# A change to a kernel

A Trainium2 kernel in raw Bass. Each change is traced through the code before it is run; then its result is given, and at the end why.

## The inputs

From the reference program:

~~~python
D_MODEL = 1024
BATCH = 1
SEQ = 512
DEPTH = 2
N_MIXERS = 2
N_A = (DEPTH + 1) // 2
N_B = DEPTH // 2
EPS = 1e-6
M_HEADS = 8
M_DV = D_MODEL // M_HEADS
M_DK = M_DV // 2
M_CHUNK = 128
GATE_CAP = 15.0
A_IN = 2 * M_HEADS * M_DK + 2 * D_MODEL + 2 * M_HEADS
G_CHUNK = 128
G_FFN = 4 * D_MODEL
G_HALF = G_FFN // 2
G_GROUP = 128
G_GROUPS = G_HALF // G_GROUP
FFN_HIDDEN = 4 * D_MODEL
DEPTH_2 = 1
Q_BLOCK = 128
H_A = 8
QK_NOPE = 128
QK_ROPE = 64
V_DIM = 128
Q_LORA = 256
KV_LORA = 128
ROPE_THETA = 10000.0
H_B = 16
KV_B = 4
GROUP = H_B // KV_B
HD_B = 64
WINDOW = 128
NUM_BUCKETS = 32
MAX_DISTANCE = 128
D_FF = 2816
CONV_W = 3
W_IN_SIZES = (Q_LORA, KV_LORA + QK_ROPE, H_B * HD_B, KV_B * HD_B, KV_B * HD_B, D_MODEL, D_MODEL)
W_IN_COLS = sum(W_IN_SIZES)
W_IN_SPLITS = tuple(int(s) for s in np.cumsum(W_IN_SIZES)[:-1])
_drawn_inputs = setup_inputs
def setup_inputs(seed=0):
    out = dict(first_inputs(seed))
    for name, value in second_inputs(seed + 1).items():
        if name != "x":
            out[name + "_2"] = value
    return out
def setup_inputs(seed=0):
    import zlib
    import numpy as np
    out = dict(_drawn_inputs(seed))
    spreads = {}
    factors = {'b_b_in': 7.853,
     'b_ln_g': 3.307,
     'b_ln_b': 8.0,
     'norm1_g_2': 5.248,
     'q_a_norm_g_2': 8.0,
     'kv_a_norm_g_2': 8.0,
     'sinks_2': 8.0,
     'conv_b_2': 19.99,
     'norm2_g_2': 7.882}
    for name, (base, spread) in spreads.items():
        noise = np.random.default_rng([zlib.crc32(name.encode()), seed]).standard_normal(out[name].shape)
        drawn = base * np.exp(spread * noise) if base else spread * noise
        out[name] = __import__('jax').numpy.asarray(drawn.astype(out[name].dtype))
    for name, factor in factors.items():
        out[name] = (out[name] * factor).astype(out[name].dtype)
    return out
~~~

## The kernel

This version passes the check below. Parts that the changes do not touch are left out, as marked.

~~~python
import math
from contextlib import ExitStack
import numpy as np
import concourse.bass as bass
from concourse import mybir
F32 = mybir.dt.float32
F32R = mybir.dt.float32r
I32 = mybir.dt.int32
ALU = mybir.AluOpType
ACT = mybir.ActivationFunctionType
AX = mybir.AxisListType.X
P = 128
S = 512
D = 1024
KB = D // P
NC = S // P
EPS = 1e-6
HID = 4 * D
HEADS = 8
# ... lines 20 to 23 left out
QL, KVL, ROPE = 256, 128, 64
WH, WKV, WD, SPAN = 16, 4, 64, 384
W_IN2 = QL + KVL + ROPE + WH * WD + 2 * WKV * WD + 2 * D
DFF = 2816
FB = DFF // P
TILE = 2048
# ... lines 30 to 34 left out
COL, at = {}, 0
for rows in ROWS:
    for name, n in rows:
        COL.setdefault(name, at)
# ... lines 39 to 45 stand in the diff
for name, tiles, blocks in PHASES:
    T0[name], N0[name] = t, n
    t, n = t + tiles, n + tiles * blocks
TOTAL_Q = n // 4
NORMS = [("x0", 8), ("q_lat", 2), ("kv_lat", 1), ("fin", 1)]
NI = {name: i for i, (name, _) in enumerate(NORMS)}
SQ0 = {name: sum(k for _, k in NORMS[:i]) for i, (name, _) in enumerate(NORMS)}
BOUNDS = {"a_out": 0, "ffn0": 1, "b_out": 2, "ffn1": 3, "out2": 4}
G0 = {"ffn0": 0, "ffn1": HID // P}
GHI0 = {"ffn0": 4, "ffn1": HID // P + 8}
PAIRS = {name: 4 * i for i, name in enumerate(["a_out last", "ffn0 first", "ffn0 last", "b_out last", "ffn1 first",
                                               "ffn1 last", "in2 first", "out2 last"])}
NEXT = {"a_out": "ffn0", "ffn0": "b_in", "b_out": "ffn1", "ffn1": "in2", "out2": "conv"}
HALF = S // 2
ADA_HEAD = 8
# ... lines 61 to 66 stand in the diff
PI_IN = float(np.nextafter(np.float32(math.pi), np.float32(0)))
def program(nc, A, out):
    ctx = ExitStack()
    with ctx:
# ... lines 71 to 75 left out
        region.at = base
# ... lines 77 to 80 left out
        def at(name, reg, shape, dt=F32, off=0):
            return nc.alloc_sbuf_tensor_at(name, shape, dt, offset=place[reg] + off)
# ... lines 83 to 90 left out
        def sem(name):
            if name not in sems:
                sems[name] = ctx.enter_context(nc.semaphore(name))
            return sems[name]
        X = at("x_res", "X", [P, KB, S])
        h_hi = at("h_hi", "H", [P, KB, S], F32R)
        h_lo = at("h_lo", "H", [P, KB, S], F32R, 16384)
        g_hi = at("g_hi", "G", [P, KB, S], F32R)
        g_lo = at("g_lo", "G", [P, KB, S], F32R, 16384)
        Y = at("y_acc", "Y", [P, KB, S])
        raw = [at(f"raw{i}", "RAW", [P, TILE], F32, i * 8192) for i in range(2)]
        w_hi = [at(f"w_hi{i}", "WHI", [P, TILE], F32R, i * 8192) for i in range(2)]
        w_lo = [at(f"w_lo{i}", "WLO", [P, TILE], F32R, i * 8192) for i in range(2)]
        ada_raw = at("ada_raw", "AD", [P, KB, 256])
        T = [at(f"tmp{i}", "T", [P, S], F32, i * 2048) for i in range(4)]
# ... lines 106 to 117 left out
        V = sm("vcols", [P, NCOL])
# ... lines 119 to 127 left out
        bank = [ctx.enter_context(nc.psum_tensor(f"bank{i}", [P, S], F32)) for i in range(8)]
# ... lines 129 to 182 left out
        qb = at("qb", "G", [P, KB, S])
        kb = at("kb", "G", [P, 2, S], F32, 16384)
        vb = at("vb", "G", [P, NC, 256], F32, 20480)
        qlat = at("qlat", "G", [P, 2, S], F32, 24576)
        ckv = at("ckv", "G", [P, 1, S], F32, 28672)
        krope = at("krope", "G", [P, 1, S], F32, 30720)
        qlat_lo = at("qlat_lo", "G", [P, 2, S], F32R, 24576)
        ckv_lo = at("ckv_lo", "G", [P, 1, S], F32R, 28672)
        qlat_hi = at("qlat_hi", "T", [P, 2, S], F32R)
# ... lines 192 to 200 stand in the diff
        sin = at("sin", "C", [P, S], F32, 2048)
        rt = [at(f"rope_tmp{i}", "S2", [P, S], F32, i * 2048) for i in range(2)]
        pos_i = at("pos_i", "Y", [P, S], I32)
        pos_f = at("pos_f", "Y", [P, S], F32, 2048)
# ... lines 205 to 208 left out
        w_bias = [at(f"w_bias{i}", "AD", [P, SPAN], F32, i * 2048) for i in range(2)]
        pt = rt + [at(f"probs_t{i}", "C", [P, S], F32, i * 2048) for i in range(2)]
        wa_p = at("wa_p", "Y", [P, 8, S])
# ... lines 212 to 214 left out
        def by_part(ap):
            x = ap[:, 0:1536].rearrange("p (k h d) -> p k h d", k=2, h=4)
            return x[:, :, :, 0:P], x[:, :, :, P:P + ROPE]
        def parts(ap):
            x = ap[:, 0:1536].rearrange("p (k n) -> p k n", k=2)
            return (x[:, :, 0:4 * P].rearrange("p k (h d) -> p k h d", h=4),
                    x[:, :, 4 * P:768].rearrange("p k (h d) -> p k h d", h=4))
        def r3(slot, kc=KB):
            return raw[slot][:, 0:kc * 256].rearrange("p (k n) -> p k n", k=kc)
        def cols(w, c0, n):
            return w.rearrange("(k p) n -> p k n", p=P)[:, :, bass.ds(c0, n)]
# ... lines 226 to 228 left out
        def f32(ap):
            return ap.bitcast(F32)
        @block.sync
        def _(sp):
            sp.dma_start(cst[:], A["cst"]).then_inc(sem("cst_in"), 16)
# ... lines 234 to 245 left out
            for a in range(ADA_HEAD):
                sp.dma_start(ada_head[a][:], cols(A["ada_w"][0], a * 256, 256)).then_inc(sem(f"ada_head{a // 2}"), 16)
            def tile_in(slot, dst, src, t):
                if t is not None:
                    sp.wait_ge(sem("split_done"), t - 1)
                sp.dma_start(dst, src).then_inc(sem(f"tile_in{slot}"), 16)
# ... lines 252 to 259 left out
            for i in range(2):
                sp.dma_start(gw_raw[:, :, 32 * i:32 * i + 8], cols(w, A_IN - 16 + 8 * i, 8)).then_inc(sem("gates_in"), 16)
# ... lines 262 to 264 left out
            def n_tiles(w, t0, n, c0=0):
                def body(i):
                    for s in range(2):
                        tile_in(s, r3(s), cols(w, (2 * i + s) * 256 + c0, 256), t0 + 2 * i + s)
                loop(sp, n // 2, body)
# ... lines 270 to 280 left out
            sp.dma_start(relb[:], A["rel_bias_2"]).then_inc(sem("t5_in"), 16)
            sp.dma_start(onehot[:], A["onehot"]).then_inc(sem("t5_in"), 16)
            sp.dma_start(bandm[:], A["bandm"]).then_inc(sem("t5_in"), 16)
# ... lines 284 to 286 left out
            sp.dma_start(bin_bc[:], row_bc(A["b_b_in"][:, 2 * D:4 * D])).then_inc(sem("bin_in"), 16)
# ... lines 288 to 291 left out
            sp.dma_start(lng_bc[:], row_bc(A["b_ln_g"])).then_inc(sem("sgu_in"), 16)
            sp.dma_start(lnb_bc[:], row_bc(A["b_ln_b"])).then_inc(sem("sgu_in"), 16)
            sp.dma_start(ws_raw[:], A["b_ws"][0].rearrange("g t s -> t g s")).then_inc(sem("sgu_in"), 16)
            n_tiles(A["b_w_in"][0], T0["b_in"] + 8, 8)
            sp.wait_ge(sem("ln_scaled"), NC)
            sp.dma_start(bs_bc[:].rearrange("p g t -> p (g t)"), row_bc(A["b_bs"])).then_inc(sem("bs_in"), 16)
            w2 = A["b_w_out"][0].rearrange("(g r) n -> r g n", r=D)
            for g in range(2):
                for j in range(4):
                    tile_in(j % 2, r3(j % 2), cols(w2[:, g, :], j * 256, 256), T0["b_out"] + 4 * g + j)
            ffn(1, T0["ffn1"])
            w, t0 = A["w_in_2"][0], T0["in2"]
            tile_in(0, r3(0), cols(w, 0, 256), t0)
            tile_in(1, r3(1)[:, :, 0:192], cols(w, QL, 192), t0 + 1)
            for half in range(2):
# ... lines 307 to 332 stand in the diff
                def ups(i, b0=b0, t0=t0):
                    for s in range(2):
                        tile_in(s, r3(s), cols(A["w_up_2"][0], 256 * i + b0 * P + s * DFF, 256), t0 + 2 * i + s)
                loop(sp, nb // 2, ups)
                t0 += nb
                for j in range(4):
                    src = down[:, b0:b0 + nb, j * 256:j * 256 + 256]
                    tile_in(j % 2, r3(j % 2, nb), src, t0 + j)
# ... lines 341 to 347 left out
        def _(pe):
            def evacuated(bk, q):
                pe.wait_ge(sem(f"evac{bk}"), q + 1)
            def tile(t, s, q, hi, lo, kc=KB, tok=False, ready=None):
                pe.wait_ge(sem("split_done"), t + 1)
                wh = w_hi[s][:, 0:kc * 256].rearrange("p (k n) -> p k n", k=kc)
                wl = w_lo[s][:, 0:kc * 256].rearrange("p (k n) -> p k n", k=kc)
                for b in range(2):
                    evacuated(2 * s + b, q)
                    for half in range(2 if tok else 1):
                        for k in range(kc):
                            if b == 0 and half == 0:
                                for which, n in ready or []:
                                    pe.wait_ge(which, n + k + 1)
                            if tok:
                                c = 2 * b + half
                                ab = [(hi[:, k, c * P:c * P + P], wh[:, k]), (hi[:, k, c * P:c * P + P], wl[:, k]),
                                      (lo[:, k, c * P:c * P + P], wh[:, k])]
                                o = bank[2 * s + b][:, half * 256:half * 256 + 256]
                            else:
                                bs = slice(b * P, b * P + P)
                                ab = [(wh[:, k, bs], hi[:, k]), (wh[:, k, bs], lo[:, k]), (wl[:, k, bs], hi[:, k])]
                                o = bank[2 * s + b][:]
                            for j, (x, y) in enumerate(ab):
                                mm = pe.matmul(o, x, y, start=(k == 0 and j == 0), stop=(k == kc - 1 and j == 2))
                    mm.then_inc(sem("block_done"), 1)
# ... lines 374 to 421 left out
            def pair(t, q, hi, lo, ready=None, between=None, within=None):
                for half in range(2):
                    hs = slice(half * HALF, half * HALF + HALF)
                    for m in range(4):
                        s, b = m // 2, m % 2
                        if half == 0:
                            pe.wait_ge(sem("split_done"), t + s + 1)
                            evacuated(m, q)
                        wh, wl = (w[s][:, 0:KB * 256].rearrange("p (k n) -> p k n", k=KB) for w in (w_hi, w_lo))
# ... lines 431 to 440 left out
                        mm.then_inc(sem("block_done" if half else "half_done"), 1)
# ... lines 442 to 602 left out
            for i in range(6):
                for s in range(2):
                    tile(2 * i + s, s, i, h_hi, h_lo, tok=i in (2, 3), ready=[(sem("h_ready"), 0)] if i == s == 0 else None)
# ... lines 606 to 614 left out
            pe.matmul(bank[6][0:WH, :], relb[:], onehot[:], start=True, stop=True).then_inc(sem("t5_mm"), 1)
# ... lines 616 to 641 left out
            for half in range(2):
                for s in range(2):
                    m = 2 * s + half
                    if half == 0:
                        pe.wait_ge(sem("split_done"), t0 + s + 1)
                    evacuated(m, q0)
                    wh, wl = (w[s][:].rearrange("p (k n) -> p k n", k=KB) for w in (w_hi, w_lo))
# ... lines 649 to 661 left out
                    mm.then_inc(sem("block_done"), 1)
# ... lines 663 to 684 left out
            t0, q0 = T0["b_out"], N0["b_out"] // 4
            for i in range(6):
                first = i < 4
                tile(t0 + i, i % 2, q0 + i // 2, h_hi if first else g_hi, h_lo if first else g_lo,
                     ready=[(sem("sgu_split"), 0 if first else 8)] if i in (0, 4) else None)
            boundary("b_out", t0 + 6, q0 + 3, g_hi, g_lo)
# ... lines 691 to 712 stand in the diff
                pe.wait_ge(sem("split_done"), t + 1)
                pe.wait_ge(sem("lat_split"), ready)
                for triples, kc in jobs:
                    evacuated(n % 4, n // 4)
                    for k in range(kc):
                        for j, (x, y) in enumerate(triples(k)):
                            mm = pe.matmul(bank[n % 4][:], x, y, start=(k == 0 and j == 0),
                                           stop=(k == kc - 1 and j == 2))
                    mm.then_inc(sem("block_done"), 1)
                    n += 1
            for i in range(2):
                wh, wl = (w[i][:, 0:1536].rearrange("p (k n) -> p k n", k=2) for w in (w_hi, w_lo))
# ... lines 725 to 727 left out
            for i in range(2):
                wh, wl = (w[i][:, 0:1024].rearrange("p (h d) -> p h d", h=4) for w in (w_hi, w_lo))
# ... lines 730 to 760 left out
            def la_pv(u):
                h, c = u // NC, u % NC
                pe.wait_ge(sem("att_pt"), u + 1)
                if c == 0 and h >= 2:
                    pe.wait_ge(sem("la_o"), h - 1)
# ... lines 766 to 769 left out
            units = HEADS * NC
            for u in range(units + LA_LAG + 2):
                if u < units:
# ... lines 773 to 775 left out
                if LA_LAG <= u < units + LA_LAG:
                    turn(0, u - LA_LAG, T[(u - LA_LAG) % 4], NC)
            def wa_span(c):
# ... lines 779 to 792 stand in the diff
                pe.wait_ge(sem("att_pt"), WA0 + u + 1)
                if c == 0 and h >= 4 and h % 2 == 0:
                    pe.wait_ge(sem("wa_o"), h // 2 - 1)
                r0 = 64 * (h % 2)
                kv, ks = h // 4, wa_span(c)
                for i, k in enumerate(ks):
# ... lines 799 to 804 stand in the diff
            for u in range(units + WA_LAG + 2):
                if u < units:
# ... lines 807 to 815 stand in the diff
            boundary("out2", t0 + 2, q0 + 1, h_hi, h_lo)
            def result_turn(b):
                o = bank[4 + b % 4 if b < 7 else 4]
# ... lines 819 to 825 left out
            for b0, nb in CONV:
                def ups(i, t0=t0, q0=q0, b0=b0):
                    for s in range(2):
                        tile(t0 + 2 * i + s, s, q0 + i, h_hi, h_lo, ready=h_halves("out2") if s == 0 and b0 == 0 else None)
                loop(pe, nb // 2, ups)
                t0, q0 = t0 + nb, q0 + nb // 2
                for j in range(4):
# ... lines 833 to 835 left out
                    tile(t0 + j, j % 2, q0 + j // 2, g_hi, g_lo, kc=nb, ready=[(sem("conv_g"), b0 + 2)] if j == 0 else None)
# ... lines 837 to 843 left out
        def _(act):
            def done(s, b, q):
                act.wait_ge(sem("block_done"), 4 * q + 2 * s + b + 1)
            def w_split(u, s, n):
                act.wait_ge(sem(f"tile_in{s}"), 16 * (u + 2))
                act.wait_ge(sem("block_done"), n)
                act.activation(w_hi[s][:], raw[s][:], ACT.Copy).then_inc(sem("hi_done"), 1)
            def step_end(u, s, q):
                w_split(u, s, 4 * q + 2 * s + 2)
            def ada_in(a, layer, piece):
                act.wait_ge(sem("ada_summed"), a)
                act.dma_start(ada_raw[:], cols(A["ada_w"][layer], piece * 256, 256)).then_inc(sem("ada_in"), 16)
# ... lines 856 to 868 left out
            def boundary(name, u, q, y, shift):
# ... lines 870 to 872 left out
                def rs_out(half, n):
                    act.wait_ge(sem(f"rs_ready{half}"), n + 1)
                    act.activation(rs_sb[:, hs[half]], bank[4 * half][:, 0:HALF], ACT.Copy).then_inc(sem(f"rs_out{half}"), 1)
# ... lines 876 to 921 left out
            for b in range(KB):
                act.wait_ge(sem("x_turned"), b + 1)
                act.activation(X[:, b], bank[b % 4][:], ACT.Copy).then_inc(sem("x_copied"), 1)
# ... lines 925 to 930 left out
            for s in range(2):
                act.wait_ge(sem(f"tile_in{s}"), 16)
                act.activation(w_hi[s][:], raw[s][:], ACT.Copy).then_inc(sem("hi_done"), 1)
            ada_in(ADA_HEAD, 0, ADA_HEAD)
            h_split(0)
            def a_in(i, kind, i0):
                for s in range(2):
                    q = i + i0
                    for b in range(2):
# ... lines 940 to 952 left out
                        x.then_inc(sem(f"evac{2 * s + b}"), 1)
# ... lines 954 to 956 left out
            def gate_step(t):
                if t == 0:
                    act.wait_ge(sem("gates_in"), 64)
                    act.activation(gw_hi[:], gw_raw[:], ACT.Copy).then_inc(sem("gw_hi"), 1)
                if 4 <= t < 8:
                    act.wait_ge(sem("k_turned"), t - 3)
                    act.activation(k_tok[:, t - 4], bank[6][:], ACT.Copy).then_inc(sem("k_tok"), 1)
# ... lines 964 to 988 left out
            for c in range(-1, NC):
# ... lines 990 to 995 left out
                for hg in range(2 if c >= 0 else 0):
                    act.wait_ge(sem("m_gated"), 2 * c + hg + 1)
                    act.activation(h_hi[:, hg:8:2, c * P:c * P + P],
                                   T[2 + hg][:].rearrange("p (h t) -> p h t", h=4), ACT.Copy).then_inc(sem("m_hi"), 1)
# ... lines 1000 to 1008 left out
            act.dma_start(t5_dram, bandm[:].unsqueeze(1).broadcast_to([WH, P, 512])).then_inc(sem("t5_out"), 16)
            def ffn(name, ada, shift):
                u0, q0 = T0[name] // 2, N0[name] // 4
                def hidden(m, j, ready, hs=slice(0, S), out_of=None, evac=True):
# ... lines 1013 to 1015 left out
                    if evac:
                        r.then_inc(sem(f"evac{m}"), 1)
# ... lines 1018 to 1020 left out
                    act.activation(g_hi[:, 2 * j + m % 2, hs], t, ACT.Copy).then_inc(sem("ffn_ghi"), 1)
                def group(g, ada=ada, last=False, first=False):
                    if first:
                        for half in range(2):
                            for m in range(4):
                                ready = ((sem("block_done"), 4 * q0 + m + 1) if half
# ... lines 1027 to 1030 left out
                    for j in range(2 if first else 0, 6 if last else 8):
# ... lines 1032 to 1034 left out
                        if j < 4:
                            for b in range(2):
                                act.wait_ge(sem("ffn_g"), G0[name] + 8 * g + 2 * j + b + 1)
                                hidden(2 * s + b, j, (sem("block_done"), 4 * q + 2 * s + b + 1))
# ... lines 1039 to 1048 left out
            def v_gelu(i, s, b):
                m = 2 * s + b
                act.wait_ge(sem(f"evac{m}"), q0 + i + 2)
# ... lines 1052 to 1063 left out
            def b_in_u(i):
                for s in range(2):
                    for b in range(2):
                        m = 2 * s + b
                        done(s, b, q0 + 4 + i)
                        act.activation(u_T[:, bass.ds(4 * i + m, 1), :].rearrange("p a n -> p (a n)"), bank[m][:],
                                       ACT.Gelu, bias=V[:, bass.ds(COL["b_b_in"] + 4 * i + m, 1)])\
                           .then_inc(sem(f"evac{m}"), 1)
                    step_end(u0 + 4 + i, s, q0 + 4 + i)
            loop(act, 4, b_in_u)
            for g in range(NSGU):
# ... lines 1075 to 1077 left out
                act.activation((h_hi if g < 8 else g_hi)[:, g % 8], u_T[:, g], ACT.Copy).then_inc(sem("sgu_hi"), 1)
# ... lines 1079 to 1086 left out
            for i in range(4):
                for s in range(2 if i else 0):
                    for b in range(2):
                        done(s, b, q0 + i)
                        m = 2 * s + b
                        src, scale = bank[m][:], 1.0
                        if i < 3:
                            dst, scale = qb[:, 4 * (i - 1) + m], WD ** -0.5
                        elif s == 0:
                            dst = kb[:, m]
# ... lines 1097 to 1103 stand in the diff
                        for m in range(4):
                            if half:
                                done(m // 2, m % 2, q0)
                            else:
                                act.wait_ge(sem("half_done"), PAIRS["in2 first"] + m + 1)
                            rows = slice(0, 64 if m == 3 else P)
                            dst = [qlat[:, 0], qlat[:, 1], ckv[:, 0], krope[0:64, 0]][m]
                            x = act.activation(dst[:, hs], bank[4 * half + m][rows, hs], ACT.Copy)
                            if half:
                                x.then_inc(sem(f"evac{m}"), 1)
                            if half and m % 2:
                                step_end(u0, m // 2, q0)
# ... lines 1116 to 1144 stand in the diff
            n, u0 = N0["low"], T0["low"] // 2
            for t, blocks in enumerate(LOW):
                for j in range(blocks):
                    act.wait_ge(sem("block_done"), n + 1)
                    if t < 2:
                        dst = qn[:, 4 * t + j] if j < 4 else qr[:, 2 * t + j - 4]
# ... lines 1151 to 1154 left out
                    act.activation(dst, bank[n % 4][:], ACT.Copy).then_inc(sem(f"evac{n % 4}"), 1)
                    n += 1
                w_split(u0 + t // 2, t % 2, n)
            scale = (P + ROPE) ** -0.5
            def turned_out(base, v, n):
# ... lines 1160 to 1162 left out
                act.activation(pt[v % 4][:, 0:n], bank[2 + v % 2][:, 0:n], ACT.Copy).then_inc(sem("att_pt"), 1)
            units = HEADS * NC
            for u in range(units + LA_LAG):
                if u < units:
# ... lines 1167 to 1169 left out
                    act.activation(T[u % 4][:], bank[4 + u % 4][:], ACT.Exp, bias=soft[:, 0, u % 8:u % 8 + 1], scale=scale,
                                   accum_out=soft[:, 1, u % 8:u % 8 + 1]).then_inc(sem("la_exp"), 1)
                if u >= LA_LAG:
                    turned_out(0, u - LA_LAG, S)
            units = WH * NC
            act.wait_ge(sem("la_o"), HEADS)
            for u in range(4, units + WA_LAG):
                h, c = u // NC - 1, u % NC
                if u >= WA_LAG:
                    turned_out(WA0, u - WA_LAG, 256 if (u - WA_LAG) % NC in (0, NC - 1) else SPAN)
                if h < WH and c == 0:
                    act.wait_ge(sem("wa_max"), h + 1)
                    i0 = 4 * (h % 2)
                    for k in range(NC):
                        n, i = 256 if k in (0, NC - 1) else SPAN, i0 + k
                        act.activation(wa_p[:, i, 0:n], wa_p[:, i, 0:n], ACT.Exp, bias=soft[:, 0, i:i + 1],
# ... lines 1186 to 1194 stand in the diff
                step_end(u0, i, q0)
            boundary("out2", u0 + 1, q0 + 1, [X[:, b] for b in range(4, KB)], None)
            def result_copy(b):
                act.wait_ge(sem("res_turned"), b + 1)
                act.activation(x_out[:, :, b * P:b * P + P],
                               bank[4 + b % 4 if b < 7 else 4][:].rearrange("p (c n) -> p c n", c=NC), ACT.Copy)\
                   .then_inc(sem("out_copied"), 1)
            u0, q0 = T0["conv"] // 2, N0["conv"] // 4
            for gi, (b0, nb) in enumerate(CONV):
                def ups(i, u0=u0, q0=q0, b0=b0):
                    for s in range(2):
                        for b in range(2):
                            m = 2 * s + b
                            done(s, b, q0 + i)
                            act.wait_ge(sem("conv_g"), 2 * i + b0 + b + 1)
                            j = s * FB + b0 + 2 * i + b
                            act.activation(T[m][:], bank[m][:], ACT.Identity,
                                           bias=V[:, bass.ds(COL["conv_b_2"] + j, 1)],
                                           scale=V[:, bass.ds(COL["conv_w_2"] + 2 * FB + j, 1)]).then_inc(sem("conv_mid"), 1)
                        if s == 0:
                            for b in range(2):
                                act.wait_ge(sem(f"evac{b}"), q0 + i + 2)
                                act.activation(T[b][:], T[b][:], ACT.Silu).then_inc(sem("conv_silu"), 1)
                        else:
                            for b in range(2):
                                act.wait_ge(sem("conv_prod"), b0 + 2 * i + b + 1)
                                act.activation(g_hi[:, bass.ds(2 * i + b, 1), :].rearrange("p a n -> p (a n)"),
                                               T[2 + b][:], ACT.Copy).then_inc(sem("conv_hi"), 1)
# ... lines 1223 to 1238 left out
            for c in (1, 3):
                act.activation(x_out[:, c], x_out[:, c], ACT.Copy, scale=rstd[:, c:c + 1]).then_inc(sem("out_normed1"), 1)
        @block.vector
        def _(dve):
            def done(s, b, q):
                dve.wait_ge(sem("block_done"), 4 * q + 2 * s + b + 1)
            def w_rest(u, s):
                dve.wait_ge(sem("hi_done"), 2 * u + s + 3)
                dve.tensor_tensor(w_lo[s][:], raw[s][:], f32(w_hi[s][:]), ALU.subtract).then_inc(sem("split_done"), 1)
# ... lines 1248 to 1271 left out
            def make_h(gain, shift):
                dve.wait_ge(sem("rs_ready"), 1)
                def rest(b):
                    dve.wait_ge(sem("hi_ready"), b + 1)
                    dve.scalar_tensor_tensor(h_lo[:, b], T[b % 4][:], mods[:, shift + b:shift + b + 1], f32(h_hi[:, b]),
                                             ALU.add, ALU.subtract).then_inc(sem("h_ready"), 1)
# ... lines 1278 to 1283 left out
            def boundary(name, q, y, add, y_gain_, gain, shift):
# ... lines 1285 to 1287 left out
                def y_out(half, m):
                    if half:
                        done(m // 2, m % 2, q)
                    else:
                        dve.wait_ge(sem("half_done"), PAIRS[name + " last"] + m + 1)
# ... lines 1293 to 1297 left out
                    if half == 0:
                        i.then_inc(sem(f"evac{m}"), 1)
# ... lines 1300 to 1387 left out
                dve.wait_ge(sem("split_done"), T0[NEXT[name]] + 2)
# ... lines 1389 to 1394 left out
            def y_block(s, b, q, y, add, squared=False, first=False, last=False):
                done(s, b, q)
                m = 2 * s + b
                if add:
                    dve.tensor_tensor(y, y, bank[m][:], ALU.add).then_inc(sem(f"evac{m}"), 1)
                else:
                    dve.tensor_copy(y, bank[m][:]).then_inc(sem(f"evac{m}"), 1)
# ... lines 1402 to 1412 left out
            for b in range(4):
                dve.sem_inc(sem(f"evac{b}"), 1)
# ... lines 1415 to 1439 left out
            dve.wait_ge(sem("split_done"), 2)
            def a_in(i, i0=0, gate=False):
                for s in range(2):
# ... lines 1443 to 1446 left out
                    if gate:
                        for b in range(2):
                            m = 2 * s + b
                            dve.wait_ge(sem(f"evac{m}"), i + i0 + 2)
# ... lines 1451 to 1546 left out
            for c in range(NC):
# ... lines 1548 to 1596 left out
                for hg in range(2):
                    dve.wait_ge(sem("m_hi"), 2 * c + hg + 1)
                    dve.tensor_tensor(h_lo[:, hg:8:2, cs], v4(T[2 + hg]), f32(h_hi[:, hg:8:2, cs]),
                                      ALU.subtract).then_inc(sem("mix_out"), 1)
# ... lines 1601 to 1610 left out
            dve.tensor_tensor(bandm[:], bank[6][0:WH, :], bandm[:], ALU.add).then_inc(sem("t5_row"), 1)
# ... lines 1612 to 1667 left out
            def v_biased(i, m):
                bias = bin_bc[:, bass.ds((2 * i + m // 2) * 256, 256)].unsqueeze(1).broadcast_to([P, 2, 256])
                dve.tensor_tensor(T[m][:].rearrange("p (c n) -> p c n", c=2),
                                  bank[m][:].rearrange("p (c n) -> p c n", c=2), bias, ALU.add)\
                   .then_inc(sem(f"evac{m}"), 1)
            dve.drain()
            for b in range(2):
                for s in range(2):
                    dve.wait_ge(sem("block_done"), 4 * q0 + 2 * b + s + 1)
# ... lines 1677 to 1717 left out
            def sgu_rest(g):
                dve.wait_ge(sem("sgu_hi"), g + 1)
                dve.tensor_tensor((h_lo if g < 8 else g_lo)[:, g % 8], u_T[:, g], f32((h_hi if g < 8 else g_hi)[:, g % 8]),
                                  ALU.subtract).then_inc(sem("sgu_split"), 1)
# ... lines 1722 to 1734 left out
            for i in range(6):
# ... lines 1736 to 1739 left out
                w_rest(u0 + i // 2, s)
            boundary("b_out", q0 + 3, [Y[:, b] for b in range(4, KB)], True, ycol[:, 2], hcol[:, 3], 48 + 24)
            ffn("ffn1", False, ycol[:, 3], col("norm1_g_2", 0, 8), None)
# ... lines 1743 to 1751 stand in the diff
            dve.drain()
            dve.tensor_copy(ang_k[:], ang_i[:])
            dve.drain()
# ... lines 1755 to 1758 left out
                src = ang_r
            dve.tensor_scalar(ang_r[:], ang_r[:], PI_IN, -PI_IN, ALU.min, ALU.max)
            dve.drain()
# ... lines 1762 to 1785 stand in the diff
                    dve.tensor_tensor(x, y, f32(hi), ALU.subtract)
                dve.drain().then_inc(sem("split_done"), 1)
            for t in range(4):
                w_rest(T0["low"] // 2 + t // 2, t % 2)
# ... lines 1790 to 1797 left out
            scale = (P + ROPE) ** -0.5
            units = HEADS * NC
            for u in range(units + LA_LAG + 4):
# ... lines 1801 to 1807 left out
                if 1 <= u <= units:
# ... lines 1809 to 1811 left out
                    dve.drain()
                    dve.tensor_scalar(T[v % 4][:], T[v % 4][:], soft[:, 2, i:i + 1], None, ALU.mult).then_inc(sem("att_p"), 1)
                v = u - LA_LAG - 3
# ... lines 1815 to 1821 stand in the diff
                h, c = u // NC, u % NC
                if u < units:
                    n, b0 = 256 if c in (0, NC - 1) else SPAN, P if c == 0 else 0
                    dve.wait_ge(sem("att_s"), WA0 + u + 1)
# ... lines 1826 to 1832 stand in the diff
                    dve.drain()
                    dve.tensor_reduce(soft[:, 0, i0:i0 + 4:3], wa_p[:, i0:i0 + 4:3, 0:256], AX, ALU.max)
                    dve.tensor_reduce(soft[:, 0, i0 + 1:i0 + 3], wa_p[:, i0 + 1:i0 + 3, 0:SPAN], AX, ALU.max)
# ... lines 1836 to 1838 left out
                if 1 <= h <= WH and c == 2:
# ... lines 1840 to 1845 left out
                    for k in range(NC):
                        n, i = 256 if k in (0, NC - 1) else SPAN, i0 + k
                        dve.tensor_scalar(wa_p[:, i, 0:n], wa_p[:, i, 0:n], soft[:, 2, i:i + 1], None, ALU.mult)\
                           .then_inc(sem("att_p"), 1)
# ... lines 1850 to 1862 stand in the diff
                    y_block(i, b, q0, X[:, 2 * i + b], True, True, i == b == 0)
                w_rest(u0, i)
            boundary("out2", q0 + 1, [X[:, b] for b in range(4, KB)], True, None, col("norm2_g_2", 0, 8), None)
            u0, q0 = T0["conv"] // 2, N0["conv"] // 4
            for gi, (b0, nb) in enumerate(CONV):
                def ups(i, u0=u0, q0=q0, b0=b0):
                    for s in range(2):
                        for b in range(2):
                            m = 2 * s + b
                            j = s * FB + b0 + 2 * i + b
                            dve.wait_ge(sem("conv_mid"), 2 * b0 + 4 * i + m + 1)
# ... lines 1874 to 1877 left out
                            dve.scalar_tensor_tensor(T[m][:, 0:S - 1], bank[m][:, 1:S], w2, T[m][:, 0:S - 1],
                                                     ALU.mult, ALU.add).then_inc(sem(f"evac{m}"), 1)
                        if s == 1:
                            dve.drain()
                            for b in range(2):
                                dve.wait_ge(sem("conv_silu"), b0 + 2 * i + b + 1)
                                dve.tensor_tensor(T[2 + b][:], T[b][:], T[2 + b][:], ALU.mult).then_inc(sem("conv_prod"), 1)
                            for b in range(2):
                                dve.wait_ge(sem("conv_hi"), b0 + 2 * i + b + 1)
                                gh, gl = (x[:, bass.ds(2 * i + b, 1), :].rearrange("p a n -> p (a n)") for x in (g_hi, g_lo))
                                dve.tensor_tensor(gl, T[2 + b][:], f32(gh), ALU.subtract).then_inc(sem("conv_g"), 1)
# ... lines 1889 to 1891 left out
                last = gi == len(CONV) - 1
# ... lines 1893 to 1908 left out
        def _(pool):
# ... lines 1910 to 1912 left out
            def boundary(name, t):
# ... lines 1914 to 1919 left out
                def w_rest(s):
                    pool.wait_ge(sem("hi_done"), t + s + 1)
                    pool.tensor_tensor(w_lo[s][:], raw[s][:], f32(w_hi[s][:]), ALU.subtract).then_inc(sem("split_done"), 1)
# ... lines 1923 to 1941 left out
            for s in range(2):
                pool.wait_ge(sem("hi_done"), s + 1)
                pool.tensor_tensor(w_lo[s][:], raw[s][:], f32(w_hi[s][:]), ALU.subtract).then_inc(sem("split_done"), 1)
# ... lines 1945 to 1954 left out
            for b in range(4):
                pool.wait_ge(sem(f"evac{b}"), N0["b_out"] // 4 + 1)
# ... lines 1957 to 1974 left out
    half = ROPE // 2
# ... lines 1976 to 2002 left out
~~~

## The check

Each version is built for the chip and then run in the instruction-level simulator with its race detector on. The run must end, and the outputs must be finite and agree with the reference within bounds. A version can fail by a data race, a semaphore race, a deadlock, NaN or inf, wrong values, a read of memory that it has not written, or a refusal by the build. The simulator fills memory that was never written with NaN and refuses most reads of bytes that still belong to an earlier tile. The race detector takes semaphore waits and drains, with what follows from them, as order. Queue order serves between TensorE's matmuls and transposes, except in the row-tile case below; on another engine it does not order a compute instruction's write after an earlier compute instruction's read, whatever the distance. It also counts as data races, when nothing orders them, two engines on one PSUM bank and 32-partition quadrant, reads included; two matmuls from different row tiles of one tiling mode into one bank and quadrant; and two Pool instructions in which different Q7 cores both read or both write the same 16 partitions, the cores being counted from each operand's start partition. A wait on an engine's compute instruction covers its earlier compute instructions. Most reads of SBUF or PSUM bytes last written under another tensor's name are refused, padding included.

## Change 1, to the kernel above

~~~diff
--- before.py
+++ after.py
@@ -39,7 +39,7 @@
         at += n
 NCOL = at
 PHASES = [("a_in", 12, 2), ("a_out", 4, 2), ("ffn0", 32, 2), ("b_in", 16, 2), ("b_out", 8, 2), ("ffn1", 32, 2),
-          ("in2", 16, 2), ("low", 4, 7), ("out2", 4, 2), ("conv", 34, 2)]
+          ("in2", 8, 2), ("low", 4, 7), ("gates", 8, 2), ("out2", 4, 2), ("conv", 34, 2)]
 LOW = [6, 6, 8, 8]
 CONV = [(0, 8), (8, 8), (16, 6)]
 T0, N0, t, n = {}, {}, 0, 0
@@ -61,6 +61,8 @@
 ADA_BY_PE = (3,)
 LA_LAG, WA_LAG = 2, 7
 WA0 = HEADS * NC
+GATE_TILES = [(half, j) for j in range(4) for half in (1, 0)]
+GATE0 = QL + KVL + ROPE + WH * WD + 2 * WKV * WD
 TWO_PI = 2 * math.pi
 PI_PARTS = [6.28125, math.floor((TWO_PI - 6.28125) * 2 ** 20) / 2 ** 20]
 PI_PARTS.append(TWO_PI - sum(PI_PARTS))
@@ -192,9 +194,10 @@
         ckv_hi = at("ckv_hi", "T", [P, 1, S], F32R, 4096)
         diag2 = at("diag2", "S2", [P, S])
         kbs = at("kb_swapped", "G", [P, 2, S], F32, 24576)
-        sig = at("sig", "U", [P, 2 * KB, S])
-        qn = at("qn", "H", [P, KB, S])
-        kn = at("kn", "H", [P, KB, S], F32, 16384)
+        qn = at("qn", "U", [P, KB, S])
+        kn = at("kn", "U", [P, KB, S], F32, 16384)
+        mix = at("mix", "U", [P, KB, S])
+        gate_t = at("gate_t", "U", [P, 8, S], F32, 16384)
         vl = at("v_lat", "Y", [P, NC, D])
         qr = at("qr", "AD", [P, 4, S])
         cos = at("cos", "C", [P, S])
@@ -307,26 +310,38 @@
                 sp.wait_ge(sem(f"h_ready{half}"), 8 * BOUNDS["ffn1"] + 8)
             sp.dma_start(pos_i[:], row_bc(A["positions_2"])).then_inc(sem("second_in"), 16)
             sp.dma_start(sink[:], row_bc(A["sinks_2"])).then_inc(sem("second_in"), 16)
-            n_tiles(w, t0 + 2, 14, QL + KVL + ROPE)
+            n_tiles(w, t0 + 2, 6, QL + KVL + ROPE)
             t0 = T0["low"]
             for i in range(2):
                 src = cols(A["w_q_b_2"][0], i * 768, 768)
                 tile_in(i, raw[i][:, 0:1536].rearrange("p (k n) -> p k n", k=2), src, t0 + i)
             for i in range(2):
                 tile_in(i, raw[i][:, 0:1024], A["w_kv_b_2"][0][:, i * 1024:i * 1024 + 1024], t0 + 2 + i)
-            n_tiles(A["w_out_2"][0], T0["out2"], 2)
+            def gate_tile(g):
+                half, j = GATE_TILES[g]
+                tile_in(g % 2, r3(g % 2), cols(w, GATE0 + half * D + j * 256, 256), T0["gates"] + g)
+            for g in range(2):
+                gate_tile(g)
             sp.wait_ge(sem("evac3"), N0["in2"] // 4 + 2)
             sp.dma_start(krope[64:128], krope[0:64]).then_inc(sem("krope_in"), 16)
             sp.wait_ge(sem("block_done"), N0["low"] + sum(LOW))
             for i in range(2):
                 sp.dma_start(kbs[64 * i:64 * i + 64], kb[64 - 64 * i:128 - 64 * i]).then_inc(sem("kbs_in"), 16)
+            for g in range(2, 4):
+                gate_tile(g)
             sp.wait_ge(sem("la_o"), HEADS)
             for h in range(WH):
                 if h >= 2:
                     sp.wait_ge(sem("wa_biased"), 4 * (h - 1))
                 skew = bass.AP(tensor=t5_dram.tensor, offset=h * P * 512 + 127, ap=[[511, P], [1, SPAN]])
                 sp.dma_start(w_bias[h % 2][:], skew).then_inc(sem(f"bias_in{h % 2}"), 16)
-            n_tiles(A["w_out_2"][0], T0["out2"] + 2, 2, 512)
+                if h % 2 and h >= 3:
+                    g = 4 + (h - 3) // 2
+                    if g < 8:
+                        gate_tile(g)
+                    else:
+                        tile_in(g % 2, r3(g % 2), cols(A["w_out_2"][0], (g - 8) * 256, 256), T0["out2"] + g - 8)
+            tile_in(1, r3(1), cols(A["w_out_2"][0], 768, 256), T0["out2"] + 3)
             down = A["w_down_2"][0].rearrange("(k p) n -> p k n", p=P)
             t0 = T0["conv"]
             for b0, nb in CONV:
@@ -691,22 +706,20 @@
             ffn("ffn1", "b_out", False)
             t0, q0 = T0["in2"], N0["in2"] // 4
             pair(t0, q0, h_hi, h_lo, "ffn1", *second_norm("ffn1"))
-            for i in range(1, 4):
-                for s in range(2):
-                    tile(t0 + 2 * i + s, s, q0 + i, h_hi, h_lo, tok=(i == 3 and s == 1))
+            for s in range(2):
+                tile(t0 + 2 + s, s, q0 + 1, h_hi, h_lo)
             stats("q_lat", [T[0], T[1]])
             pe.wait_ge(sem("sq_ready"), SQ0["kv_lat"] + 1)
             for c in range(NC):
                 mm = pe.matmul(bank[4][:, c:c + 1], T[2][:, c * P:c * P + P], ones[:, 0:1], start=(c == 0),
                                stop=(c == NC - 1), skip_group_check=True)
             mm.then_inc(sem("sq_used"), 1)
-            tile(t0 + 8, 0, q0 + 4, h_hi, h_lo)
+            tile(t0 + 4, 0, q0 + 2, h_hi, h_lo)
             spread("q_lat")
             spread("kv_lat", bank[5][:], diag2)
-            tile(t0 + 9, 1, q0 + 4, h_hi, h_lo)
-            with pe.Fori(1, 4) as i:
-                for s in range(2):
-                    tile(t0 + 8 + 2 * i + s, s, q0 + 4 + i, h_hi, h_lo)
+            tile(t0 + 5, 1, q0 + 2, h_hi, h_lo)
+            tile(t0 + 6, 0, q0 + 3, h_hi, h_lo)
+            tile(t0 + 7, 1, q0 + 3, h_hi, h_lo, tok=True)
             t0, n = T0["low"], N0["low"]
             def low(s, t, jobs, ready):
                 nonlocal n
@@ -779,14 +792,14 @@
                 return list(range(max(0, c - 1), min(NC, c + 2)))
             def wa_scores(u):
                 h, c = u // NC, u % NC
-                if u >= 4:
-                    pe.wait_ge(sem("wa_biased"), u - 3)
+                if u >= 3:
+                    pe.wait_ge(sem("wa_biased"), u - 2)
                 kv = h // 4
                 r = slice(64 * (h % 2), 64 * (h % 2) + 64)
                 keys = (kb if kv % 2 == h % 2 else kbs)[r, kv // 2, :]
                 ks = wa_span(c)
                 n = len(ks) * P
-                pe.matmul(bank[4 + u % 4][:, 0:n], qb[r, h // 2, c * P:c * P + P], keys[:, ks[0] * P:ks[0] * P + n],
+                pe.matmul(bank[4 + u % 3][:, 0:n], qb[r, h // 2, c * P:c * P + P], keys[:, ks[0] * P:ks[0] * P + n],
                           start=True, stop=True).then_inc(sem("att_s"), 1)
             def wa_pv(u):
                 h, c = u // NC, u % NC
@@ -799,6 +812,21 @@
                     mm = pe.matmul(bank[(h // 2) % 2][r0:r0 + 64, c * P:c * P + P], vb[:, k, kv * 64:kv * 64 + 64],
                                    pt[u % 4][:, i * P:i * P + P], start=(i == 0), stop=(i == len(ks) - 1))
                 mm.then_inc(sem("att_pv"), 1)
+            def gate_step_k(n):
+                i, k = n // KB, n % KB
+                g, b = i // 2, i % 2
+                s = g % 2
+                if k == 0:
+                    if b == 0:
+                        pe.wait_ge(sem("split_done"), T0["gates"] + g + 1)
+                    if i:
+                        last = N0["gates"] + i - 1
+                        pe.wait_ge(sem(f"evac{last % 4}"), last // 4 + 2)
+                wh, wl = (w[s][:].rearrange("p (k n) -> p k n", k=KB)[:, k, b * P:b * P + P] for w in (w_hi, w_lo))
+                for j, (x, y) in enumerate([(wh, h_hi[:, k]), (wh, h_lo[:, k]), (wl, h_hi[:, k])]):
+                    mm = pe.matmul(bank[7][:], x, y, start=(k == 0 and j == 0), stop=(k == KB - 1 and j == 2))
+                if k == KB - 1:
+                    mm.then_inc(sem("block_done"), 1)
             pe.wait_ge(sem("kbs_in"), 32)
             units = WH * NC
             pe.wait_ge(sem("la_o"), HEADS)
@@ -807,9 +835,13 @@
                     wa_scores(u)
                 if WA_LAG + 2 <= u:
                     wa_pv(u - WA_LAG - 2)
+                if u < units:
+                    gate_step_k(2 * u)
                 if WA_LAG <= u < units + WA_LAG:
                     v = u - WA_LAG
                     turn(WA0, v, wa_p[:, v % 8], len(wa_span(v % NC)))
+                if u < units:
+                    gate_step_k(2 * u + 1)
             t0, q0 = T0["out2"], N0["out2"] // 4
             for i in range(2):
                 tile(t0 + i, i % 2, q0 + i // 2, h_hi, h_lo, ready=[(sem("mixed"), 0)] if i == 0 else None)
@@ -1097,7 +1129,19 @@
                         else:
                             dst = vb[:, 2 * b:2 * b + 2, :].rearrange("p c n -> p (c n)")
                         act.activation(dst, src, ACT.Copy, scale=scale).then_inc(sem(f"evac{m}"), 1)
-                    step_end(u0 + i, s, q0 + i)
+                    if i < 3:
+                        step_end(u0 + i, s, q0 + i)
+                        continue
+                    act.wait_ge(sem(f"tile_in{s}"), 16 * (u0 + i + 2))
+                    done(s, 1, q0 + i)
+                    for x, y in zip(parts(w_hi[s]), by_part(raw[s])):
+                        act.activation(x, y, ACT.Copy)
+                    act.drain().then_inc(sem("hi_done"), 1)
+                if i == 2:
+                    for j in range(3):
+                        act.wait_ge(sem("lat_normed"), j + 1)
+                        act.activation([qlat_hi[:, 0], qlat_hi[:, 1], ckv_hi[:, 0]][j],
+                                       [qlat[:, 0], qlat[:, 1], ckv[:, 0]][j], ACT.Copy).then_inc(sem("lat_hi"), 1)
                 if i == 0:
                     for half in range(2):
                         hs = slice(half * HALF, half * HALF + HALF)
@@ -1116,29 +1160,6 @@
                     act.drain()
                     for j, x in enumerate([qlat[:, 0], qlat[:, 1], ckv[:, 0]]):
                         act.activation(T[j][:], x, ACT.Square).then_inc(sem("sq_ready"), 1)
-            def gates(i, low=False):
-                for s in range(2):
-                    for b in range(2):
-                        m = 2 * s + b
-                        done(s, b, q0 + 4 + i)
-                        act.activation(sig[:, bass.ds(4 * i + m, 1), :].rearrange("p a n -> p (a n)"), bank[m][:],
-                                       ACT.Sigmoid).then_inc(sem(f"evac{m}"), 1)
-                    if not low:
-                        step_end(u0 + 4 + i, s, q0 + 4 + i)
-                        continue
-                    act.wait_ge(sem(f"tile_in{s}"), 16 * (u0 + 4 + i + 2))
-                    done(s, 1, q0 + 4 + i)
-                    for x, y in zip(parts(w_hi[s]), by_part(raw[s])):
-                        act.activation(x, y, ACT.Copy)
-                    act.drain().then_inc(sem("hi_done"), 1)
-            gates(0)
-            for j in range(3):
-                act.wait_ge(sem("lat_normed"), j + 1)
-                act.activation([qlat_hi[:, 0], qlat_hi[:, 1], ckv_hi[:, 0]][j], [qlat[:, 0], qlat[:, 1], ckv[:, 0]][j],
-                               ACT.Copy).then_inc(sem("lat_hi"), 1)
-            with act.Fori(1, 3) as i:
-                gates(i)
-            gates(3, True)
             act.wait_ge(sem("angles"), 1)
             act.activation(sin[:], ang_r[:], ACT.Sin)
             act.activation(cos[:], ang_c[:], ACT.Sin).then_inc(sem("sincos"), 1)
@@ -1186,9 +1207,18 @@
                                        accum_out=soft[:, 1, i:i + 1])
                     act.activation(soft[:, 3, i0:i0 + 4], soft[:, 0, i0:i0 + 4], ACT.Exp, bias=sink[:, h:h + 1])
                     act.drain().then_inc(sem("wa_exp"), 1)
+                if u % NC == 0 and u <= units:
+                    i = u // NC - 1
+                    n = N0["gates"] + i
+                    act.wait_ge(sem("block_done"), n + 1)
+                    if i >= 8:
+                        act.wait_ge(sem("gate_used"), 2 * (i // 4 - 2) + i % 2 + 1)
+                    act.activation(gate_t[:, i % 8], bank[7][:], ACT.Tanh, scale=0.5).then_inc(sem(f"evac{n % 4}"), 1)
+                    if i % 2:
+                        w_split((T0["gates"] + i // 2) // 2, i // 2 % 2, n + 1)
             for b in range(KB):
                 act.wait_ge(sem("mix_ready"), b + 1)
-                act.activation(h_hi[:, b], sig[:, b], ACT.Copy).then_inc(sem("mix_hi"), 1)
+                act.activation(h_hi[:, b], mix[:, b], ACT.Copy, scale=0.5).then_inc(sem("mix_hi"), 1)
             u0, q0 = T0["out2"] // 2, N0["out2"] // 4
             for i in range(2):
                 y_squares(i, [X[:, 2 * i + b] for b in range(2)])
@@ -1743,9 +1773,9 @@
             u0, q0 = T0["in2"] // 2, N0["in2"] // 4
             dve.wait_ge(sem("second_in"), 32)
             dve.tensor_copy(pos_f[:], pos_i[:])
-            for i in range(4):
-                for s in range(2):
-                    w_rest(u0 + i, s)
+            for s in range(2):
+                w_rest(u0, s)
+            dve.drain()
             dve.tensor_scalar(pos_f[:], pos_f[:], inv_freq, None, ALU.mult)
             dve.drain()
             dve.tensor_scalar(ang_i[:], pos_f[:], 1.0 / TWO_PI, None, ALU.mult)
@@ -1762,24 +1792,23 @@
             dve.scalar_tensor_tensor(ang_c[:], ang_r[:], -1.0, ang_r[:], ALU.mult, ALU.min)
             dve.drain()
             dve.tensor_scalar(ang_c[:], ang_c[:], TWO_PI / 4, None, ALU.add).then_inc(sem("angles"), 1)
+            for s in range(2):
+                w_rest(u0 + 1, s)
             variance("q_lat", QL)
             diagonal("q_lat")
             variance("kv_lat", KVL, bank[4][:, 0:NC])
             diagonal("kv_lat", diag2)
-            w_rest(u0 + 4, 0)
+            w_rest(u0 + 2, 0)
             dve.wait_ge(sem("rs_ready"), NI["kv_lat"] + 1)
             for x, gain, r in [(qlat[:, 0], col("q_a_norm_g_2", 0), RS), (qlat[:, 1], col("q_a_norm_g_2", 1), RS),
                                (ckv[:, 0], col("kv_a_norm_g_2"), bank[5])]:
                 dve.scalar_tensor_tensor(x, x, gain, r[:], ALU.mult, ALU.mult).then_inc(sem("lat_normed"), 1)
-            w_rest(u0 + 4, 1)
+            w_rest(u0 + 2, 1)
             for j in range(3):
                 dve.wait_ge(sem("lat_hi"), j + 1)
                 o, x, hi = [(qlat_lo[:, 0], qlat[:, 0], qlat_hi[:, 0]), (qlat_lo[:, 1], qlat[:, 1], qlat_hi[:, 1]),
                             (ckv_lo[:, 0], ckv[:, 0], ckv_hi[:, 0])][j]
                 dve.tensor_tensor(o, x, f32(hi), ALU.subtract).then_inc(sem("lat_split"), 1)
-            with dve.Fori(1, 3) as i:
-                for s in range(2):
-                    w_rest(u0 + 4 + i, s)
             for s in range(2):
                 dve.wait_ge(sem("hi_done"), T0["low"] + s + 1)
                 for x, y, hi in zip(parts(w_lo[s]), by_part(raw[s]), parts(w_hi[s])):
@@ -1815,7 +1844,7 @@
                 if v >= 0 and v % NC == NC - 1:
                     h = v // NC
                     dve.wait_ge(sem("att_pv"), v + 1)
-                    dve.tensor_tensor(sig[:, h], sig[:, h], bank[h % 2][:], ALU.mult).then_inc(sem("la_o"), 1)
+                    dve.tensor_copy(mix[:, h], bank[h % 2][:]).then_inc(sem("la_o"), 1)
             dve.wait_ge(sem("second_in"), 32)
             units = WH * NC
             for u in range(units + WA_LAG + 4):
@@ -1826,7 +1855,7 @@
                     dve.wait_ge(sem(f"bias_in{h % 2}"), 16 * (h // 2 + 1))
                     if u >= 8:
                         dve.wait_ge(sem("att_turned"), WA0 + u - 7)
-                    dve.tensor_tensor(wa_p[:, u % 8, 0:n], bank[4 + u % 4][:, 0:n], w_bias[h % 2][:, b0:b0 + n], ALU.add)\
+                    dve.tensor_tensor(wa_p[:, u % 8, 0:n], bank[4 + u % 3][:, 0:n], w_bias[h % 2][:, b0:b0 + n], ALU.add)\
                        .then_inc(sem("wa_biased"), 1)
                 if u < units and c == NC - 1:
                     i0 = 4 * (h % 2)
@@ -1850,13 +1879,23 @@
                 v = u - WA_LAG - 3
                 if v >= 0 and v % (2 * NC) == 2 * NC - 1:
                     b = v // (2 * NC)
+                    ib = 4 * (b // 2) + b % 2
+                    n = N0["gates"] + ib + 2
+                    dve.wait_ge(sem(f"evac{n % 4}"), n // 4 + 2)
+                    g_b, g_a = gate_t[:, ib % 8], gate_t[:, (ib + 2) % 8]
+                    dve.scalar_tensor_tensor(mix[:, b], g_a, 1.0, mix[:, b], ALU.add, ALU.mult)
                     dve.wait_ge(sem("att_pv"), WA0 + v + 1)
-                    dve.tensor_tensor(sig[:, 8 + b], sig[:, 8 + b], bank[b % 2][:], ALU.mult).then_inc(sem("wa_o"), 1)
+                    dve.scalar_tensor_tensor(g_b, g_b, 1.0, bank[b % 2][:], ALU.add, ALU.mult).then_inc(sem("wa_o"), 1)
                     dve.drain()
-                    dve.tensor_tensor(sig[:, b], sig[:, b], sig[:, 8 + b], ALU.add).then_inc(sem("mix_ready"), 1)
+                    dve.tensor_tensor(mix[:, b], mix[:, b], g_b, ALU.add).then_inc(sem("mix_ready"), 1)
+                    dve.drain().then_inc(sem("gate_used"), 1)
+                if 10 <= u and (u - 10) % 8 == 0 and (u - 10) // 8 < 8:
+                    g = (u - 10) // 8
+                    w_rest((T0["gates"] + g) // 2, g % 2)
             for b in range(KB):
                 dve.wait_ge(sem("mix_hi"), b + 1)
-                dve.tensor_tensor(h_lo[:, b], sig[:, b], f32(h_hi[:, b]), ALU.subtract).then_inc(sem("mixed"), 1)
+                dve.scalar_tensor_tensor(h_lo[:, b], mix[:, b], 0.5, f32(h_hi[:, b]), ALU.mult, ALU.subtract)\
+                   .then_inc(sem("mixed"), 1)
             u0, q0 = T0["out2"] // 2, N0["out2"] // 4
             for i in range(2):
                 for b in range(2):
~~~

### Trace

1. Inventory of the diff, in its order.
   - PHASES: in2 shrinks to 8 tiles and a "gates" phase of 8 tiles is added. GATE_TILES and GATE0 are new.
   - Buffers: sig goes. qn/kn move from H to U. mix (U, 0) and gate_t (U, 16384) are added.
   - sync: 6 n_tiles in in2; gate tiles 0-1 before krope, 2-3 after kbs, 4-7 and out2 tiles inside the bias loop.
   - PE: in2 is shortened. wa_scores uses bank[4 + u % 3] with wait u - 2. gate_step_k writes bank[7] in the window loop, with waits on split_done and evac.
   - ACT: the low split moves to in2 i == 3 and lat_hi to i == 2. The window loop gains a Tanh of bank 7, an evac increment and w_split. The mix copy is scaled 0.5.
   - DVE: w_rest is re-placed. la_o becomes a copy to mix. Gate products, gate_used and w_rest at u = 10 + 8g are added, plus a new h_lo form.

2. Constants. T0: in2 104, low 112, gates 116, out2 124, conv 128. N0: in2 208, low 224, gates 252, out2 268, conv 276. Before the change low began at 240 and out2 at 240 + 28 = 268, so the totals agree. Every N0 after in2 is a multiple of four.

3. Space. mix and gate_t each take 8·512·4 = 16384 bytes; together they fill the 32768 bytes that sig held in U. qn and kn fill the same two halves.
   - Does mix[:, h] destroy a qn that is still read? `dve.wait_ge(sem("att_pv"), v + 1)` with v = 4h+3 puts head h's last product first, and that follows its scores. mix is written whole before any read under its name.
   - gate_t replaces kn only after PE's `pe.wait_ge(sem("la_o"), HEADS)` and the block_done that follows, so that order holds.

4. The shortened in2, traced for a cycle. w_rest(u, s) waits hi_done 2u+s+3, so it splits tile 2u+2+s.
   - With u0 = 52, w_rest(u0, s) gives tiles 106 and 107, which PE consumes at once.
   - w_rest(u0+1, s) gives 108 and 109. PE's tile(t0+4) is 108 and precedes the spreads; tile(t0+5) is 109. Both are split before DVE's rs_ready wait.
   - w_rest(u0+2, 0) needs the hi of tile 110, which ACT makes after tile 108's blocks. Those precede spread on PE, so DVE reaches lat_normed.
   - w_rest(u0+2, 1) needs the hi of tile 111, made after tile 109. ACT emits it before its lat_normed waits.
   - The low tiles 112 and 113 come from ACT i == 3 and the explicit DVE subtraction. No cycle appears here.

5. First gate tiles. w_rest(T0["low"]//2 + t//2, t%2) for t = 2, 3 is u = 57, splitting tiles 116 and 117. Gate tiles 0 and 1 are therefore ready before the window loop. Bank 7 was last used by latent scores; PE's la_o wait covers their readers. From then on the window scores use banks 4, 5 and 6. With three banks, scores(u) waits for wa_biased u - 2, which counts unit u - 3, the last reader of that bank.

6. Gate block timing on PE. gate_step_k(n) has i = n//8, k = n%8, and two calls per u. Block 0 covers u = 0..3, block 1 u = 4..7, block 2 starts at u = 8, block 15 ends at u = 63. At k = 0 and i > 0, PE waits `sem(f"evac{last % 4}")` at last//4 + 2.
   - evac values: one initial increment plus one per block on that bank. After block 251 each evac is 1 + 63 = 64. Block 252 brings evac0 to 65 and 253 brings evac1 to 65. So 252//4 + 2 = 65 can be met only by the matching Tanh.

7. First trip, u = 4. PE calls gate_step_k(8), i = 1, k = 0, and waits evac0 >= 65. ACT's loop starts at u = 4. It makes no turned_out, since u < WA_LAG = 7, and waits wa_max 1, which DVE gives after unit 3. It then waits block_done 253, reached on PE at u = 3, and runs Tanh. PE passes.

8. Trip u = 7. PE runs gate_step_k(14), then turn(WA0, 0, ...), then gate_step_k(15), which ends block 1 with block_done 254. ACT at u = 7 runs turned_out(WA0, 0), supplied by that turn.

9. Trip u = 8, the first with both a lagged turn and a new block. Does the evac wait on PE depend on something later in PE's queue?
   - PE order is wa_scores(8), no wa_pv (8 < 9), `gate_step_k(2 * u)` = gate_step_k(16), and only then `turn(WA0, v, ...)` with v = 1.
   - gate_step_k(16): i = 2, k = 0, g = 1, last = 253. It waits split_done 118 (met), then evac1 >= 253//4 + 2 = 65.
   - evac1's 65th increment is ACT's Tanh for i = 1, in ACT iteration u = 8 (`i = u // NC - 1`).
   - In that iteration ACT first reaches `turned_out(WA0, u - WA_LAG, ...)` = unit 1, which copies bank[2 + 1 % 2] = bank 3 into pt.
   - Unit 1 is put into bank 3 by turn(v = 1), which stands after gate_step_k(16) in PE's queue.

10. Is the link from turn to turned_out certain? The wait lines of turned_out are left out. DVE's printed `dve.wait_ge(sem("att_turned"), WA0 + u - 7)` frees wa_p slot u % 8 after turn u - 8, so att_turned reads WA0 + v + 1 once turn v is done. The ACT copy needs that turn's bank contents, and la_pv/wa_pv take them through att_pt, so its wait must be for turn v itself. A smaller count would read bank 3 before it was written for unit 1. ScalarE's queue is strict FIFO by the Trainium skill's PSUM page, so Tanh cannot pass turned_out. TensorE's matmuls likewise start in program order, so turn(1) cannot pass the waiting gate matmul.

11. The cycle: PE at gate_step_k(16) waits evac1 = 65; ACT at turned_out(1) waits turn(1); turn(1) is behind gate_step_k(16). The only other suppliers of evac1 are out2 and later phases, also behind PE. DVE cannot break it: it can process unit 8, whose scores were issued, and normalise unit 1's probabilities, but it issues neither the turn nor the gate evacuation. The hold is independent of speeds.

12. Remaining places.
   - DVE w_rest at u = 10 splits tile 118, with hi from ACT at u = 8; its lag fits PE's need at u = 16, but is never reached.
   - gate_t slots: block i ≥ 8 waits gate_used 2(i//4 - 2) + i%2 + 1. For i = 8 that is 1, after b = 0, which used slots 0 and 2; for i = 10 it is again 1, which also covers slot 2.
   - Scaling: tanh(x/2)+1 is twice the sigmoid, and the 0.5 in the copy and in h_lo removes it.
   - SBUF operands and Tanh from PSUM are legal for their engines.

13. Weighing: the earlier phases, layout and counts close. The first fault met is the circular wait at window unit 8, present on every schedule because each link is queue order or an exact count. The omitted wait in turned_out is an inferred link. The forecast is that the run stops there with PE, ACT and then DVE and sync waiting for ever.

Verdict before the run: it deadlocks (chance of passing: 4 in 100).

### Result

The version deadlocked.

~~~text
DeadlockException: Deadlock detected!
simulate(): machine quiescent with 55 timeline(s) still parked — deadlock:
  core 0 I-12564: parked on SemWait { wait: SyncWait { sync_type: semaphore, id: 192, ant_name: Some("att_turned"), wait_mode: sem_ge_imm, wait_value: Some(34), wait_reg: None }, receive_overhead_ns: 8 }
  core 0 I-16479: parked on SemWait { wait: SyncWait { sync_type: semaphore, id: 190, ant_name: Some("att_s"), wait_mode: sem_ge_imm, wait_value: Some(42), wait_reg: None }, receive_overhead_ns: 11 }
  core 0 I-17755: parked on SemWait { wait: SyncWait { sync_type: semaphore, id: 247, ant_name: Some("var_ready0"), wait_mode: sem_ge_imm, wait_value: Some(9), wait_reg: None }, receive_overhead_ns: 35 }
[cut]
~~~

## Trying a fix

Steps 9 to 11 found it: ACT's `att_turned` 34 is WA0 + 2, the turn of unit 1, and DVE's `att_s` 42 awaits unit 9. The message is cut. Tanh must precede `turned_out` in ACT's iteration; this keeps the interleaving on PE.

~~~diff
--- before.py
+++ after.py
@@ -1197,4 +1197,13 @@
             for u in range(4, units + WA_LAG):
                 h, c = u // NC - 1, u % NC
+                if u % NC == 0 and u <= units:
+                    i = u // NC - 1
+                    n = N0["gates"] + i
+                    act.wait_ge(sem("block_done"), n + 1)
+                    if i >= 8:
+                        act.wait_ge(sem("gate_used"), 2 * (i // 4 - 2) + i % 2 + 1)
+                    act.activation(gate_t[:, i % 8], bank[7][:], ACT.Tanh, scale=0.5).then_inc(sem(f"evac{n % 4}"), 1)
+                    if i % 2:
+                        w_split((T0["gates"] + i // 2) // 2, i // 2 % 2, n + 1)
                 if u >= WA_LAG:
                     turned_out(WA0, u - WA_LAG, 256 if (u - WA_LAG) % NC in (0, NC - 1) else SPAN)
@@ -1208,13 +1217,4 @@
                     act.activation(soft[:, 3, i0:i0 + 4], soft[:, 0, i0:i0 + 4], ACT.Exp, bias=sink[:, h:h + 1])
                     act.drain().then_inc(sem("wa_exp"), 1)
-                if u % NC == 0 and u <= units:
-                    i = u // NC - 1
-                    n = N0["gates"] + i
-                    act.wait_ge(sem("block_done"), n + 1)
-                    if i >= 8:
-                        act.wait_ge(sem("gate_used"), 2 * (i // 4 - 2) + i % 2 + 1)
-                    act.activation(gate_t[:, i % 8], bank[7][:], ACT.Tanh, scale=0.5).then_inc(sem(f"evac{n % 4}"), 1)
-                    if i % 2:
-                        w_split((T0["gates"] + i // 2) // 2, i // 2 % 2, n + 1)
             for b in range(KB):
                 act.wait_ge(sem("mix_ready"), b + 1)
~~~

At u = 4i the Tanh of block i - 1 now needs only `block_done` from PE's previous iteration, and ACT's earlier turns were issued by then. The `gate_used` counts come from DVE at u = 17 + 8b, well before ACT's u = 36, 40, 52 and 56. The `w_split` tiles are already requested by sync. No buffer or count changes. A race or value fault after unit 8, which the deadlock hid, is the main remaining risk. Chance of passing: 84 in 100.

The patched version passed the check.

The run confirms that this order ends the circular wait and that the lines behind it hold; the patched version was not run on a chip. It cures the fault and drops no part of the change, but ACT's copy and `Exp` now queue behind the `Tanh`. "must precede" is too strong: on PE, `turn` ahead of `gate_step_k(2 * u)` also breaks this cycle. Giving 34 to ACT rests on a left-out wait.

## Why change 1 failed

The deciding rule is that a release must not stand behind work that waits for something which the party held by it issues only behind its hold. It comes from the code's waits, with the Trainium skill's PSUM page stating in-order ScalarE issue and in-order matmuls. Before the change PE's window loop had no evac wait ahead of `turn`. A chip would hang too: the hang page lists unsatisfiable semaphore waits as a usual cause.

The trace in hindsight. The forecast was right, and by the real cause. Step 9 decided it, and step 10 rightly inferred the left-out wait that closes the link. Step 11 holds in its conclusion but is false in one remark: out2 and later phases are not the only other suppliers of evac1, since the `Tanh` of gate blocks 5, 9 and 13 raises it too. Those blocks also stand behind the stopped PE, so the cycle remains. Step 1 is loose in one item: the last out2 tile is loaded after the bias loop, not inside it. The layout, count and scaling checks of steps 3 and 12 concern lines whose text the patched version keeps, and it passed with them; only the `Tanh` block, with its gate_used wait, stands elsewhere.

To carry over. When new work is interleaved into a lagged software pipeline across two in-order queues, take the first trip where both the lagged stage and a bank hand-back are active. Then compare, on each queue, whether the release stands before or after the work that depends on the other queue.
